# A change to a kernel

A Trainium2 kernel in raw Bass for eight cores. Each change is traced through the code before it is run; then its result is given, and at the end why.

## The inputs

From the reference program:

~~~python
D_MODEL = 1024
BATCH = 8
SEQ = 2048
DEPTH = 1
DEC_BATCH = 128
DEC_SEQ = 8
PAST_LEN = 16384
MIX_WIDTH = D_MODEL
RET_HEADS = 4
RET_DK = (MIX_WIDTH // 2) // RET_HEADS
RET_DV = RET_DK
RET_W = RET_HEADS * RET_DK
HG_HEADS = 4
HG_DK = (MIX_WIDTH - RET_W) // HG_HEADS
HG_DV = HG_DK
HG_W = HG_HEADS * HG_DK
IN_COLS = 4 * RET_W + 4 * HG_W
D_FF = 4 * D_MODEL
CHUNK = 64
ROPE_BASE = 10000.0
NORM_EPS = 1e-6
def setup_inputs(seed: int = 0) -> dict:
    key = jax.random.key(seed)
    ks = jax.random.split(key, 16)
    f32 = jnp.float32
    nrm = lambda k, shape, s: jax.random.normal(k, shape, f32) * s
    return {
        "x_prompt": nrm(ks[0], (BATCH, SEQ, D_MODEL), 1.0),
        "x_sample": nrm(ks[1], (DEC_BATCH, DEC_SEQ, D_MODEL), 1.0),
        "state_ret": nrm(ks[2], (DEPTH, DEC_BATCH, RET_HEADS, RET_DK, RET_DV), 0.3),
        "state_hgrn": nrm(ks[3], (DEPTH, DEC_BATCH, HG_HEADS, HG_DK, HG_DV), 0.3),
        "norm_mix_w": 1.0 + nrm(ks[4], (DEPTH, D_MODEL), 0.02),
        "w_in": nrm(ks[5], (DEPTH, D_MODEL, IN_COLS), D_MODEL ** -0.5),
        "ret_norm_w": 1.0 + nrm(ks[6], (DEPTH, RET_DV), 0.02),
        "hgrn_norm_w": 1.0 + nrm(ks[7], (DEPTH, HG_DV), 0.02),
        "lb_logits": nrm(ks[8], (DEPTH + 1, HG_W), 0.5),
        "w_out": nrm(ks[9], (DEPTH, MIX_WIDTH, D_MODEL), MIX_WIDTH ** -0.5),
        "norm_ffn_w": 1.0 + nrm(ks[10], (DEPTH, D_MODEL), 0.02),
        "w_up": nrm(ks[11], (DEPTH, D_MODEL, D_FF), D_MODEL ** -0.5),
        "w_down": nrm(ks[12], (DEPTH, D_FF, D_MODEL), D_FF ** -0.5),
        "final_norm_w": 1.0 + nrm(ks[13], (D_MODEL,), 0.02),
    }
~~~

## The kernel

This version passes the check below. Parts that the changes do not touch are left out, as marked.

~~~python
import numpy as np
import ml_dtypes
from contextlib import ExitStack
import concourse.bass as bass
import concourse.mybir as mybir
from concourse.bass_utils import run_bass_kernel_spmd
F32 = mybir.dt.float32
BF16 = mybir.dt.bfloat16
AF = mybir.ActivationFunctionType
ALU = mybir.AluOpType
AX = mybir.AxisListType
NCORES = 8
NT = 17
D = 1024
DFF = 4096
EPS = 1e-6
SCALE = 128.0 ** -0.5
GAM = [1.0 - 2.0 ** (-5.0 - h) for h in range(4)]
ROW = 2048
GAP = 64
SBUF_BASE = 16640
SBUF_END = 229344
CB_ORDER = (5, 4, 3, 7, 0, 1, 2, 6)
LOAD_ORDER = (5, 4, 0, 1, 2, 6, 3, 7)
CAST_ACT = (5, 7, 9, 11, 13)
BLOCKS = [[0, 1, 2], [3, 4, 5], [6, 7, 8], [9, 10, 11], [12, 13, 14], [15, 16]]
NB = len(BLOCKS)
NPIECE = 16 * NB
NR = 6
SAMPLE = (1, 2, 3, 4)
class Places:
    def __init__(self, nc, at):
        self.nc = nc
        self.at = at
    def __call__(self, name, shape, dtype):
        n = 4 if dtype == F32 else 2
        for s in shape:
            n *= s
        t = self.nc.alloc_sbuf_tensor_at(name, [128] + list(shape), dtype, offset=self.at)
        self.at += (n + 63) // 64 * 64
        assert self.at <= SBUF_END, (name, self.at)
        return t[tuple(slice(None) for _ in range(len(shape) + 1))]
def bc_mid(ap2, n):
    return ap2.unsqueeze(1).broadcast_to([128, n, ap2.shape[1]])
def bc_last(ap2, n):
    return ap2.unsqueeze(2).broadcast_to([128, ap2.shape[1], n])
def heads(ap2):
    return ap2.rearrange("p (h d) -> p h d", h=4)
def build_nc():
    nc = bass.Bass("TRN2", target_bir_lowering=False)
    def din(name, shape, dt=F32):
        return nc.dram_tensor(name, list(shape), dt, kind="ExternalInput").ap()
    def dout(name, shape, dt=F32):
        return nc.dram_tensor(name, list(shape), dt, kind="ExternalOutput").ap()
# ... lines 55 to 76 left out
    wu_s = nc.dram_tensor("wu_s", [8, 128, 8, 512], BF16, kind="Internal").ap()
    wd_s = nc.dram_tensor("wd_s", [8, 128, 4, 1024], BF16, kind="Internal").ap()
    wo_s = nc.dram_tensor("wo_s", [128, 8, 1024], BF16, kind="Internal").ap()
    with ExitStack() as ctx:
        A = Places(nc, SBUF_BASE)
# ... lines 82 to 154 left out
        def q_of(j, h):
            return qtT[0][:, h, :] if j == 16 else qtP[j // 2 % 2][:, h, j % 2, :]
        def k_of(j, h):
            return ktT[:, h, :] if j == 16 else ktP[j // 2 % 2][:, h, j % 2, :]
        def half_heads(bufs, i):
            return bufs[i // 2 % 2][:, 2 * (i % 2):2 * (i % 2) + 2, :, :].rearrange("p h i t -> p (h i t)")
        A2 = Places(nc, at_ogT)
        S0f = [A2(f"S0f{k}", [8, 128], F32) for k in range(3)]
# ... lines 163 to 182 left out
        ps = [ctx.enter_context(nc.psum_tensor(f"ps{k}", [128, 512], F32))[:, :] for k in range(8)]
        def PS4(k):
            return heads(ps[k])
        def PST(k):
            return ps[k].bitcast(BF16).rearrange("p (k t) -> p k t", k=8)
        RING = (0, 1, 2)
        T0, T1, RA, RU, RO = 3, 4, 5, 6, 7
        def sem(name):
            return ctx.enter_context(nc.semaphore(name))
# ... lines 192 to 225 left out
        a_e2 = sem("a_e2")
        v_qtT = sem("v_qtT")
        v_ktT = sem("v_ktT")
        g_qrot = sem("g_qrot")
        g_ktm = sem("g_ktm")
# ... lines 231 to 309 left out
        NCST = 3
        FREE = {5: a_tanh, 4: a_silq, 3: a_gate, 7: a_gateh, 0: v_rotq, 1: v_rotk, 2: v_vp, 6: a_vph}
        ORDER = [(cb, i) for cb in LOAD_ORDER for i in range(2)]
        STEP = {}
# ... lines 314 to 324 left out
        EARLY = 6
        OP_BANKS = [[RING[(len(ORDER) + 2 * l + half) % 3] for half in range(2)] for l in range(3)]
        def up_bank(b, f):
            return (f + 2) % 6 if b in SAMPLE else f % 8
        def tr_bank(b, l):
            return (3, 5, 7)[l] if b == 0 else 7
        NEXT = ({0: (("out", 0),), 2: (("tr", 0), ("out", 1)), 4: (("tr", 1), ("out", 2)), 6: (("tr", 2),)},
                {1: (("out", 0),), 2: (("out", 1),), 3: (("tr", 0), ("out", 2)), 4: (("tr", 1),), 6: (("tr", 2),)})
        AFTER = ((1, 2, 3), (2, 3, 3))
        LATE = ((0, 0, 0), (0, 1, 1))
        block = ctx.enter_context(nc.Block())
        @block.sync
        def _(sp):
            def load_consts(pairs, done):
                for dst, src in pairs:
                    sp.dma_start(out=dst, in_=src).then_inc(done, 16)
            def load_x_mixer(i):
                if i >= 2:
                    sp.wait_ge(v_h, i - 1)
                sp.dma_start(out=xt[i % 2], in_=x[i]).then_inc(d_x[i % 2], 16)
            def load_win(n):
                if n >= 4:
                    done = [k for k in range(n - 3) if (k in CAST_ACT) == (n - 4 in CAST_ACT)]
                    sp.wait_ge(a_win if n - 4 in CAST_ACT else v_win, len(done))
                sp.dma_start(out=wf[n % 4], in_=w_in[LOAD_ORDER[n // 2], :, 4 * (n % 2):4 * (n % 2) + 4, :]).then_inc(d_wf[n % 4], 16)
            def load_cs(p):
                if p >= 2:
                    sp.wait_ge(v_rotk, 2 * p - 2)
                sp.dma_start(out=cs[p % 2], in_=cs_d[p]).then_inc(d_cs[p % 2], 16)
# ... lines 354 to 381 left out
            def load_state(u):
                h, half = u // 2 % 4, u % 2
                src = (sret, shg)[u // 8]
                if u >= 4:
                    sp.wait_ge(d_s1[u % 4], 16 * (u // 4))
                elif u == 3:
                    sp.wait_ge(d_st, 32)
                else:
                    sp.wait_ge(p_pm, 2 * u + 2)
                sp.dma_start(out=S0f[u % 4], in_=src[h, half]).then_inc(d_s0[u % 4], 16)
            def store_state(u):
                h, half = u // 2 % 4, u % 2
                dst = (srs, shs)[u // 8]
                if u < 8:
                    sp.wait_ge(a_s1, u + 1)
                else:
                    sp.wait_ge(v_s1, u - 7)
                sp.dma_start(out=dst[h, half], in_=S0f[u % 4]).then_inc(d_s1[u % 4], 16)
            def uses(b, l):
                return sum(len(BLOCKS[k]) > l for k in range(b % 2, b + 1, 2))
            def load_x(b, l):
                if l < len(BLOCKS[b]):
                    if b >= 2:
                        sp.wait_ge(d_y[b % 2][l], 16 * uses(b - 2, l))
                    sp.dma_start(out=Xb[b % 2][:, l, :], in_=x[BLOCKS[b][l]]).then_inc(d_xb[b % 2][l], 16)
            def store_y(b, l):
                if l < len(BLOCKS[b]):
                    sp.wait_ge(v_y, first[b] + l + 1)
                    sp.dma_start(out=y[BLOCKS[b][l]], in_=Xb[b % 2][:, l, :]).then_inc(d_y[b % 2][l], 16)
# ... lines 411 to 427 left out
            for n in range(NPIECE):
# ... lines 429 to 432 left out
                elif n == 5:
                    sp.wait_ge(p_hT, NT)
                    sp.wait_ge(v_ktT, NT)
                elif n == 8:
                    sp.wait_ge(d_std, 16 * 8)
# ... lines 438 to 474 left out
        def _(g):
# ... lines 476 to 487 left out
            def stage(n):
                if n < 8:
                    g.dma_start(out=wu_s[n].rearrange("p (a k) n -> p a (k n)", a=2), in_=w_up[n, :, :, 0:ROW]).then_inc(d_stu, 16)
                elif n == 8:
                    g.dma_start(out=wo_s.rearrange("p (a k) n -> p a (k n)", a=4), in_=w_out[:, :, 0:ROW]).then_inc(d_sto, 16)
                elif n < 17:
                    g.dma_start(out=wd_s[n - 9].rearrange("p (a f) n -> p a (f n)", a=2), in_=w_down[n - 9, :, :, 0:ROW]).then_inc(d_std, 16)
            def rotated(i, first, second, dst):
                rv = rt[first], rt[second]
                x_cos = rv[0].rearrange("p (h two) d -> p h two d", two=2)
                x_sin = rv[1].rearrange("p (h two) d -> p h two d", two=2)
                dv = dst.rearrange("p h (two d) -> p h two d", two=2)
                g.tensor_tensor(out=dv[:, :, 0, :], in0=x_cos[:, :, 0, :], in1=x_sin[:, :, 1, :], op=ALU.subtract)
                return g.tensor_tensor(out=dv[:, :, 1, :], in0=x_sin[:, :, 0, :], in1=x_cos[:, :, 1, :], op=ALU.add)
            def decayed_cs(i):
                if i == 0:
                    g.wait_ge(d_gt, 16)
                g.wait_ge(d_cs[i // 2 % 2], 16 * (i // 4 + 1))
                if i >= 1:
                    g.wait_ge(v_rotq, i)
                tab = cs[i // 2 % 2][:, :, i % 2, :].unsqueeze(2).broadcast_to([128, 2, 4, 64])
                pw = gtab[:, 0 if i < 16 else 1, 2, :].unsqueeze(1).unsqueeze(3).broadcast_to([128, 2, 4, 64])
                g.tensor_tensor(out=qtab, in0=tab, in1=pw, op=ALU.mult).then_inc(g_qtab, 1)
            def rotated_q(i):
                g.wait_ge(v_rotq, i + 1)
                if i >= 2:
                    g.wait_ge(p_qk, i - 1)
                rotated(i, 0, 1, qrot[i % 2]).then_inc(g_qrot, 1)
            def rotated_k(i):
                g.wait_ge(v_rotk, i + 1)
                if i >= 2:
                    g.wait_ge(p_ur, i - 1)
                rotated(i, 2, 3, ktm[i % 2]).then_inc(g_ktm, 1)
            def decayed_ret(j):
                g.wait_ge(v_Sr, j + 1)
                g.tensor_tensor(out=Sr, in0=Sr, in1=bc_last(gtab[:, 0, 1, :], 128), op=ALU.mult).then_inc(g_Sr, 1)
            def decayed_hg(j, c):
                g.wait_ge(v_Sh, 2 * j + c + 1)
                last = lastP[j // 2 % 2][:, :, j % 2, c:c + 1]
                g.tensor_tensor(out=Sh, in0=Sh, in1=last.broadcast_to([128, 4, 128]), op=ALU.mult).then_inc(g_Sh, 1)
            def normed_ret(j):
                g.wait_ge(v_t1r, j + 1)
                g.wait_ge(a_rr, j + 1)
                g.tensor_tensor(out=ogT[:, j, 0:4, :], in0=heads(t1r), in1=heads(rsr),
                                op=ALU.mult).then_inc(g_ogr, 1)
            def normed_hg(j):
                g.wait_ge(v_t1h, j + 1)
                g.wait_ge(a_rh, j + 1)
                g.tensor_tensor(out=ogT[:, j, 4:8, :], in0=heads(t1h), in1=heads(rsh),
                                op=ALU.mult).then_inc(g_ogh, 1)
# ... lines 538 to 562 left out
            def normed_sample(s):
                h = 2 * (s % 2)
                g.wait_ge(v_t1s, s + 1)
                g.wait_ge(a_rs, s + 1)
                g.tensor_tensor(out=ogT[:, NT - 1, 4 * (s // 2) + h:4 * (s // 2) + h + 2, :], in0=heads(t1r)[:, 0:2, :],
                                in1=heads(rsr)[:, 0:2, :], op=ALU.mult).then_inc(g_ogs, 1)
# ... lines 569 to 578 left out
                g.tensor_tensor(out=Vexp[u % 2][:, 4 * k:4 * k + 4, :], in0=bc_last(rowm[:, s0:s0 + 4], 128),
                                in1=bc_mid(src[:, h, :], 4), op=ALU.mult).then_inc(g_vx, 1)
            for b in range(NB):
                n = 128 * len(BLOCKS[b])
                if b in SAMPLE:
                    u0 = 4 * SAMPLE.index(b)
                    expanded(u0, 0)
                    expanded(u0, 1)
                for f in range(1, 32, 2):
                    m = 32 * b + f
                    g.wait_ge(a_rl, m + 1)
                    if b >= 1:
                        if f < 28:
                            g.wait_ge(p_q, 7 * (b - 1) + f // 4 + 1)
                        else:
                            g.wait_ge(p_dn, first[b])
                    g.tensor_tensor(out=aT[:, f, 0:n], in0=rl[m % 4][:, 0:n], in1=rl[m % 4][:, 0:n],
                                    op=ALU.mult).then_inc(g_aT, 1)
                    if b in SAMPLE and f < 24 and f % 4 == 3:
                        expanded(u0 + f // 8 + 1, f // 4 % 2)
                if b in SAMPLE:
                    normed_sample(SAMPLE.index(b))
        @block.tensor
        def _(pe):
            def proj(cb, i):
                bank = bank_of[i, cb]
                n = CB_ORDER.index(cb)
                if i == 0:
                    m = 2 * LOAD_ORDER.index(cb) + 2
                    acts = len([k for k in CAST_ACT if k < m])
                    pe.wait_ge(v_win, m - acts)
                    if acts:
                        pe.wait_ge(a_win, acts)
                if cb == 5:
                    pe.wait_ge(a_hT, min(i // 2 * 2 + 2, NT))
                if (cb, i) in last_use:
                    cb0, i0 = last_use[cb, i]
                    pe.wait_ge(FREE[cb0], i0 + 1)
                if cb in (3, 4, 5, 7) and i < 16:
                    for k in range(2):
                        h = 2 * (i % 2) + k
                        for kc in range(8):
                            mm = pe.matmul(ps[bank][:, 256 * k:256 * k + 256].rearrange("p (i t) -> p i t", i=2),
                                           lhsT=win[n][:, kc, h * 128:(h + 1) * 128], rhs=hT[:, i // 2 * 2:i // 2 * 2 + 2, kc, :],
                                           start=kc == 0, stop=kc == 7)
                elif cb in (3, 4, 5, 7):
                    for h in range(4):
                        for kc in range(8):
                            mm = pe.matmul(PS4(bank)[:, h, :], lhsT=win[n][:, kc, h * 128:(h + 1) * 128], rhs=hT[:, i, kc, :],
                                           start=kc == 0, stop=kc == 7)
                else:
                    for kc in range(8):
                        mm = pe.matmul(ps[bank], lhsT=hT[:, i, kc, :], rhs=win[n][:, kc, :],
                                       start=kc == 0, stop=kc == 7)
                mm.then_inc(p_cb[cb], 1)
            def h_transposes(i):
                pe.wait_ge(v_h, i + 1)
                if i >= 1:
                    pe.wait_ge(a_hT, i)
                if i >= 4:
                    pe.wait_ge(v_qkT, i - 3)
                for kc in range(8):
                    mm = pe.transpose(out=PST(T0)[:, kc, :], in_=hbf[i % 2][:, kc * 128:(kc + 1) * 128], identity=ident)
                mm.then_inc(p_hT, 1)
            def qk_transposes(j):
                pe.wait_ge(g_qrot, j + 1)
                pe.wait_ge(g_ktm, j + 1)
                pe.wait_ge(a_hT, min(j + 4, NT))
                for h in range(4):
                    pe.transpose(out=PST(T0)[:, h, :], in_=qrot[j % 2][:, h, :], identity=ident)
                for h in range(4):
                    mm = pe.transpose(out=PST(T0)[:, 4 + h, :], in_=ktm[j % 2][:, h, :], identity=ident)
                mm.then_inc(p_qk, 1)
            def kt_transposes(j):
                pe.wait_ge(v_ktT, j + 1)
                if j >= 1:
                    pe.wait_ge(a_lh, j)
                for h in range(4):
                    mm = pe.transpose(out=PST(T1)[:, h, :], in_=k_of(j, h), identity=ident)
                mm.then_inc(p_kt, 1)
            def scores_ret(j):
                pe.wait_ge(v_qkT, j + 1)
                if j >= 1:
                    pe.wait_ge(v_ATh, j)
                for h in range(4):
                    mm = pe.matmul(PS4(RA)[:, h, :], lhsT=qkT[:, 4 + h, :], rhs=qkT[:, h, :], start=True, stop=True)
                mm.then_inc(p_Ar, 1)
            def scores_hg(j):
                pe.wait_ge(v_qtT, j + 1)
                pe.wait_ge(v_ktT, j + 1)
                pe.wait_ge(v_ATm, j + 1)
                for h in range(4):
                    mm = pe.matmul(PS4(RA)[:, h, :], lhsT=k_of(j, h), rhs=q_of(j, h), start=True, stop=True)
                mm.then_inc(p_Ah, 1)
            def update_ret(j):
                pe.wait_ge(v_vp, j + 1)
                if j >= 1:
                    pe.wait_ge(v_Sh, 2 * j)
                for h in range(4):
                    mm = pe.matmul(PS4(RU)[:, h, :], lhsT=ktm[j % 2][:, h, :], rhs=vp[j % 2][:, h, :], start=True, stop=True)
                mm.then_inc(p_ur, 1)
            def out_ret(j):
                pe.wait_ge(v_ATm, j + 1)
                if j >= 1:
                    pe.wait_ge(a_Sbr, j)
                    pe.wait_ge(v_t1h, j)
                for h in range(4):
                    pe.matmul(PS4(RO)[:, h, :], lhsT=vp[j % 2][:, h, :], rhs=ATm[:, h, :], start=True, stop=False)
                    mm = pe.matmul(PS4(RO)[:, h, :], lhsT=Sbr[:, h, :], rhs=qkT[:, h, :], start=False, stop=True)
                mm.then_inc(p_or, 1)
            def update_hg(j, c):
                if c == 0:
                    pe.wait_ge(v_ktmh, 2 * j + 1)
                    pe.wait_ge(a_vph, j + 1)
                    pe.wait_ge(v_Sr, j + 1)
                else:
                    pe.wait_ge(v_ktmh, 2 * j + 2)
                    pe.wait_ge(v_Sh, 2 * j + 1)
                for h in range(4):
                    mm = pe.matmul(PS4(RU)[:, h, :], lhsT=ktz[c][:, h, :], rhs=vph[j % 2][:, h, :], start=True, stop=True)
                mm.then_inc((p_u1, p_u2)[c], 1)
            def out_hg(j):
                pe.wait_ge(v_ATh, j + 1)
                pe.wait_ge(v_t1r, j + 1)
                pe.wait_ge(a_Sbh, 2 * j + 1)
                for h in range(4):
                    pe.matmul(PS4(RO)[:, h, :], lhsT=vph[j % 2][:, h, :], rhs=ATh[:, h, :], start=True, stop=False)
                    pe.matmul(PS4(RO)[:, h, 0:64], lhsT=Sbh[1][:, h, :], rhs=q_of(j, h)[:, 0:64], start=False, stop=False)
                    mm = pe.matmul(PS4(RO)[:, h, 64:128], lhsT=Sbh[0][:, h, :], rhs=q_of(j, h)[:, 64:128], start=False, stop=True)
                mm.then_inc(p_oh, 1)
            def sums_ret(j):
                pe.wait_ge(a_sqr, j + 1)
                pe.wait_ge(v_ktmh, 2 * j + 2)
                pe.matmul(ps[T1], lhsT=ones, rhs=sqr, start=True, stop=True).then_inc(p_ssr, 1)
            def sums_hg(j):
                pe.wait_ge(a_sqh, j + 1)
                pe.wait_ge(a_lr, j + 1)
                pe.matmul(ps[T1], lhsT=ones, rhs=sqh, start=True, stop=True).then_inc(p_ssh, 1)
            pe.wait_ge(d_c0, 16 * 3)
            pe.wait_ge(g_init, 6)
            h_transposes(0)
            h_transposes(1)
            for cb, i in ORDER[0:16]:
                proj(cb, i)
                if (cb, i) == (6, 1):
                    h_transposes(2)
                elif (cb, i) == (3, 1):
                    h_transposes(3)
            for s in range(2, 17):
                j = s - 2
                units = STEP[s]
                proj(*units[0])
                qk_transposes(j)
                proj(*units[1])
                kt_transposes(j)
                scores_ret(j)
                proj(*units[2])
                scores_hg(j)
                update_ret(j)
                proj(*units[3])
                out_ret(j)
                update_hg(j, 0)
                proj(*units[4])
# ... lines 742 to 752 left out
            def up_freed(m):
                pe.wait_ge(a_rl, m + 1)
# ... lines 755 to 791 left out
            def h2_transposes(b, l):
# ... lines 793 to 802 left out
                if b >= 1:
                    pe.wait_ge(v_x1, min(first[b] + AFTER[b - 1 in SAMPLE][l], first[b + 1]))
                for kc in range(8):
                    mm = pe.transpose(out=PST(tr_bank(b, l))[:, kc, :], in_=h2[t % 2][:, kc * 128:(kc + 1) * 128], identity=ident)
                mm.then_inc(p_h2T, 1)
            def sample_out(u):
# ... lines 809 to 813 left out
                O = PS4(6)[:, h, :]
# ... lines 815 to 822 left out
            def sample_update(u, k):
                h = u // 2 % 4
                pe.wait_ge(g_vx, 2 * u + k + 1)
                if u % 4 or k:
                    pe.wait_ge(v_us, 2 * u + k)
                pe.matmul(ps[7], lhsT=(ktm[0] if u < 8 else ktmh)[:, h, :], rhs=Vexp[u % 2][:, 4 * k:4 * k + 4, :],
                          start=True, stop=True).then_inc(p_us, 1)
            def sample_sums(s):
                pe.wait_ge(v_us, 8 * s + 8)
                pe.wait_ge(a_sqs, s + 1)
                sq = (sqr if s < 2 else sqh)[:, 0:256]
                pe.matmul(ps[7][:, 0:256], lhsT=ones, rhs=sq, start=True, stop=True).then_inc(p_sss, 1)
# ... lines 835 to 973 left out
        def _(v):
# ... lines 975 to 980 left out
            def normed(i):
                v.wait_ge(a_ss1, i + 1)
                if i >= 2:
                    v.wait_ge(p_hT, i - 1)
                v.tensor_scalar(out=hbf[i % 2], in0=xt[i % 2], scalar1=ss1[:, i % 2, :], scalar2=None,
                                op0=ALU.mult).then_inc(v_h, 1)
            def cast_win(n):
                v.wait_ge(d_wf[n % 4], 16 * (n // 4 + 1))
                for k in range(4):
                    kc = 4 * (n % 2) + k
                    op = v.tensor_scalar(out=win[CB_ORDER.index(LOAD_ORDER[n // 2])][:, kc, :], in0=wf[n % 4][:, k, :],
                                         scalar1=nmixT[:, kc:kc + 1], scalar2=None, op0=ALU.mult)
                op.then_inc(v_win, 1)
            def copy_qkT(j):
                v.wait_ge(p_qk, j + 1)
                if j >= 1:
                    v.wait_ge(p_or, j)
                v.tensor_copy(out=qkT, in_=PST(T0)).then_inc(v_qkT, 1)
            def copy_ktz(j, c):
                v.wait_ge(p_kt, j + 1)
                if j >= 1:
                    v.wait_ge((p_u1, p_u2)[c], j)
                r = slice(64 * c, 64 * c + 64)
                v.tensor_copy(out=ktz[c][r], in_=PST(T1)[r, 0:4, :]).then_inc(v_ktmh, 1)
            def copy_ktmh():
                v.wait_ge(p_kt, NT)
                v.wait_ge(p_u1, 16)
                v.tensor_copy(out=ktmh, in_=PST(T1)[:, 0:4, :]).then_inc(v_ktmh, 1)
            def mask_ret(j):
                v.wait_ge(p_Ar, j + 1)
                mk = 0 if j < 16 else 2
                v.tensor_tensor(out=ATm, in0=PS4(RA), in1=bc_mid(masks[:, mk, :], 4), op=ALU.mult).then_inc(v_ATm, 1)
            def mask_hg(j):
                v.wait_ge(p_Ah, j + 1)
                if j >= 1:
                    v.wait_ge(p_oh, j)
                mk = 1 if j < 16 else 3
                v.tensor_tensor(out=ATh, in0=PS4(RA), in1=bc_mid(masks[:, mk, :], 4), op=ALU.mult).then_inc(v_ATh, 1)
            def state_ret(j):
                v.wait_ge(p_ur, j + 1)
                if j >= 1:
                    v.wait_ge(g_Sr, j)
                    v.wait_ge(a_Sbr, j)
                v.tensor_tensor(out=Sr, in0=Sr, in1=PS4(RU), op=ALU.add).then_inc(v_Sr, 1)
            def state_hg(j, c):
                n = 2 * j + c
                v.wait_ge((p_u1, p_u2)[c], j + 1)
                if n >= 1:
                    v.wait_ge(g_Sh, n)
                    v.wait_ge(a_Sbh, n)
                v.tensor_tensor(out=Sh, in0=Sh, in1=PS4(RU), op=ALU.subtract).then_inc(v_Sh, 1)
            def gated_ret(j):
                v.wait_ge(a_sqr, j + 1)
                v.wait_ge(a_gate, j // 2 * 2 + 2)
                if j >= 1:
                    v.wait_ge(g_ogr, j)
                v.scalar_tensor_tensor(out=heads(t1r), in0=PS4(RO), scalar=nwT[:, 0:1], in1=gateP[j // 2 % 2][:, :, j % 2, :],
                                       op0=ALU.mult, op1=ALU.mult).then_inc(v_t1r, 1)
            def gated_hg(j):
                v.wait_ge(a_sqh, j + 1)
                v.wait_ge(a_gateh, j // 2 * 2 + 2)
                if j >= 1:
                    v.wait_ge(g_ogh, j)
                v.scalar_tensor_tensor(out=heads(t1h), in0=PS4(RO), scalar=nwT[:, 1:2], in1=gatehP[j // 2 % 2][:, :, j % 2, :],
                                       op0=ALU.mult, op1=ALU.mult).then_inc(v_t1h, 1)
            def rotary(i, cb):
                bank = bank_of[i, cb]
                r0 = 0 if cb == 0 else 2
                v.wait_ge(p_cb[cb], i + 1)
                if i >= 1:
                    v.wait_ge(g_qrot if cb == 0 else g_ktm, i)
                if cb == 0:
                    v.wait_ge(g_qtab, i + 1)
                    pv = ps[bank].rearrange("p (h two d) -> p h two d", h=4, two=2)
                    for k in range(2):
                        op = v.tensor_tensor(out=rt[k].rearrange("p (h two) d -> p h two d", two=2), in0=pv,
                                             in1=qtab[:, k].unsqueeze(2).broadcast_to([128, 4, 2, 64]), op=ALU.mult)
                    op.then_inc(v_rotq, 1)
                    return
                v.wait_ge(d_cs[i // 2 % 2], 16 * (i // 4 + 1))
                tab = cs[i // 2 % 2]
                pv = ps[bank].rearrange("p (h d) -> p h d", h=8)
                v.tensor_tensor(out=rt[r0], in0=pv, in1=bc_mid(tab[:, 0, i % 2, :], 8), op=ALU.mult)
                v.tensor_tensor(out=rt[r0 + 1], in0=pv, in1=bc_mid(tab[:, 1, i % 2, :], 8),
                                op=ALU.mult).then_inc(v_rotk, 1)
            def decay(i):
                v.wait_ge(a_tanh, i + 1)
                b1 = B1[i % 2]
                for k in range(4 if i == 16 else 2):
                    h = k if i == 16 else 2 * (i % 2) + k
                    c = slice(128 * k, 128 * k + 128) if i == 16 else slice(256 * k, 256 * k + 256)
                    op = v.tensor_scalar(out=b1[:, c], in0=b1[:, c], scalar1=homl[:, h:h + 1],
                                         scalar2=lbh[:, h:h + 1], op0=ALU.mult, op1=ALU.add)
                op.then_inc(v_f, 1)
            def scan(i):
                v.wait_ge(a_ln, i + 1)
                if i >= 2:
                    v.wait_ge(v_ktT, i - 1)
                    v.wait_ge(a_e2, i - 1)
                v.tensor_tensor_scan(out=B3[i % 2], data0=scanm[:, 0 if i < 16 else 1, :], data1=B2[i % 2], initial=0.0,
                                     op0=ALU.mult, op1=ALU.add).then_inc(v_scan, 1)
            def kt_qt(i):
                v.wait_ge(a_e2, i + 1)
                if i < 16 and i >= 4:
                    v.wait_ge(p_Ah, i // 2 * 2 - 2)
                v.scalar_tensor_tensor(out=ktT.rearrange("p h t -> p (h t)") if i == 16 else half_heads(ktP, i), in0=B1[i % 2],
                                       scalar=-1.0, in1=B3[i % 2], op0=ALU.add, op1=ALU.mult).then_inc(v_ktT, 1)
                v.wait_ge(a_silq, i + 1)
                if i < 16 and i >= 4:
                    v.wait_ge(p_oh, i // 2 * 2 - 2)
                v.scalar_tensor_tensor(out=qtT[0].rearrange("p h t -> p (h t)") if i == 16 else half_heads(qtP, i), in0=B4[i % 2],
                                       scalar=SCALE, in1=B2[i % 2], op0=ALU.mult, op1=ALU.mult).then_inc(v_qtT, 1)
            def values_ret(i):
                v.wait_ge(p_cb[2], i + 1)
                if i >= 2:
                    v.wait_ge(p_ur, i - 1)
                v.tensor_tensor(out=vp[i % 2], in0=PS4(bank_of[i, 2]), in1=bc_last(gtab[:, 0 if i < 16 else 1, 0, :], 128),
                                op=ALU.mult).then_inc(v_vp, 1)
            v.wait_ge(v_lb, 3)
            normed(0)
            cast_win(0)
            normed(1)
            cast_win(1)
            cast_win(2)
            decay(0)
            cast_win(3)
            decay(1)
            cast_win(4)
            cast_win(6)
            v.wait_ge(g_scanm, 3)
            scan(0)
            rotary(0, 0)
            scan(1)
            cast_win(8)
            rotary(1, 0)
            kt_qt(0)
            rotary(0, 1)
            kt_qt(1)
            cast_win(10)
            rotary(1, 1)
            normed(2)
            v.wait_ge(d_gt, 16)
            values_ret(0)
            cast_win(12)
            values_ret(1)
            normed(3)
            cast_win(14)
            cast_win(15)
            v.wait_ge(d_cst, 16 * NCST)
            v.wait_ge(g_pad, 2)
            for s in range(2, 17):
                j = s - 2
                first_half = s % 2 == 0
                copy_qkT(j)
                if first_half:
                    decay(s)
                mask_ret(j)
                copy_ktz(j, 0)
                if first_half and s < 16:
                    decay(s + 1)
                mask_hg(j)
                state_ret(j)
                copy_ktz(j, 1)
                state_hg(j, 0)
                if s == 2:
                    normed(4)
                gated_ret(j)
                scan(s)
                rotary(s, 0)
                kt_qt(s)
                rotary(s, 1)
                state_hg(j, 1)
                values_ret(s)
                gated_hg(j)
                if s + 3 < NT:
                    normed(s + 3)
            def gated_sample(s):
                h = 2 * (s % 2)
                v.wait_ge(a_sqs, s + 1)
                v.wait_ge(p_us, 8 * s + 8)
                v.wait_ge(a_gate if s < 2 else a_gateh, NT)
                v.scalar_tensor_tensor(out=t1r[:, 0:256], in0=ps[6][:, 128 * h:128 * h + 256],
                                       scalar=nwT[:, s // 2:s // 2 + 1], in1=(gate if s < 2 else gateh)[0][:, 128 * h:128 * h + 256],
                                       op0=ALU.mult, op1=ALU.mult).then_inc(v_t1s, 1)
            def sample_states(u, k):
                h, half = u // 2 % 4, u % 2
                v.wait_ge(d_s0[u % 4], 16 * (u // 4 + 1))
                v.wait_ge(a_s0b, u + 1)
                v.wait_ge(p_us, 2 * u + k + 1)
                st = S0f[u % 4][:, 4 * k:4 * k + 4, :]
                v.tensor_tensor(out=st, in0=st, in1=PS4(7), op=ALU.add if u < 8 else ALU.subtract).then_inc(v_us, 1)
                if u >= 8 and k == 1:
                    v.wait_ge(v_us, 2 * u + 2)
                    evec = heads(B2[0])[:, h, :].rearrange("p (j e) -> p j e", e=8)[:, 8 * half:8 * half + 8, 7]
                    v.tensor_tensor(out=S0f[u % 4], in0=S0f[u % 4], in1=bc_last(evec, 128), op=ALU.mult).then_inc(v_s1, 1)
            def residual(b, l):
                t = first[b] + l
                xb = Xb[b % 2][:, l, :]
                if b >= 1:
                    v.wait_ge(p_pm, t + 1)
                v.wait_ge(d_xb[b % 2][l], 16 * sum(len(BLOCKS[k]) > l for k in range(b % 2, b + 1, 2)))
                for half in range(2):
                    xh = xb[:, half * 512:(half + 1) * 512]
                    if b == 0 and half == 0:
                        v.wait_ge(p_ph, l + 1)
                    if half == 1:
                        v.wait_ge(p_pm, t + 1)
                    op = v.tensor_tensor(out=xh, in0=xh, in1=ps[OP_BANKS[l][half] if b == 0 else 6 + half], op=ALU.add)
                    if b == 0 and half == 0:
                        op.then_inc(v_xh, 1)
                op.then_inc(v_x1, 1)
            def normed_residual(b, l):
                t = first[b] + l
                v.wait_ge(a_ss2, t + 1)
                if t >= 2:
                    v.wait_ge(p_h2T, t - 1)
                v.scalar_tensor_tensor(out=h2[t % 2], in0=Xb[b % 2][:, l, :], scalar=ss2[:, t % 2, :], in1=nffn,
                                       op0=ALU.mult, op1=ALU.mult).then_inc(v_h2, 1)
            def squared_relu(b, f):
                m = 32 * b + f
                n = 128 * len(BLOCKS[b])
                v.wait_ge(a_rl, m + 1)
                if b >= 1:
                    if f < 28:
                        v.wait_ge(p_q, 7 * (b - 1) + f // 4 + 1)
                    else:
                        v.wait_ge(p_dn, first[b])
                v.tensor_tensor(out=aT[:, f, 0:n], in0=rl[m % 4][:, 0:n], in1=rl[m % 4][:, 0:n],
                                op=ALU.mult).then_inc(v_aT, 1)
            def result(b, l):
                t = first[b] + l
                xb = Xb[b % 2][:, l, :]
                v.wait_ge(p_dn, t + 1)
                for half in range(2):
                    xh = xb[:, half * 512:(half + 1) * 512]
                    op = v.tensor_tensor(out=xh, in0=xh, in1=ps[2 * l + half], op=ALU.add)
                op.then_inc(v_x2, 1)
            def normed_result(b, l):
                t = first[b] + l
                xb = Xb[b % 2][:, l, :]
                v.wait_ge(a_ss3, t + 1)
                v.scalar_tensor_tensor(out=xb, in0=xb, scalar=ss3[:, t % 2, :], in1=nfin,
                                       op0=ALU.mult, op1=ALU.mult).then_inc(v_y, 1)
            def normed_result_half(b, l, half):
                t = first[b] + l
                xh = Xb[b % 2][:, l, 512 * half:512 * half + 512]
                if half == 0:
                    v.wait_ge(a_ss3, t + 1)
                op = v.scalar_tensor_tensor(out=xh, in0=xh, scalar=ss3[:, t % 2, :], in1=nfin[:, 512 * half:512 * half + 512],
                                            op0=ALU.mult, op1=ALU.mult)
                if half == 1:
                    op.then_inc(v_y, 1)
# ... lines 1233 to 1302 left out
        def _(a):
            cnt = [0]
            def rstd(ss, n, done):
                cnt[0] += 1
                a.activation(out=ss, in_=ss, func=AF.Ln, scale=1.0 / n, bias=epst[:, 0:1]).then_inc(a_c, 1)
                a.wait_ge(a_c, cnt[0])
                a.activation(out=ss, in_=ss, func=AF.Exp, scale=-0.5).then_inc(done, 1)
            def square_x(i):
                a.wait_ge(d_x[i % 2], 16 * (i // 2 + 1))
                if i >= 2:
                    a.wait_ge(p_hT, i - 1)
                    a.wait_ge(v_h, i - 1)
                cnt[0] += 1
                a.activation(out=hbf[i % 2], in_=xt[i % 2], func=AF.Square, accum_out=ss1[:, i % 2, :]).then_inc(a_c, 1)
                a.wait_ge(a_c, cnt[0])
                rstd(ss1[:, i % 2, :], D, a_ss1)
            def copy_hT(i):
                a.wait_ge(p_hT, i + 1)
                a.activation(out=hT[:, i, :, :], in_=PST(T0), func=AF.Copy).then_inc(a_hT, 1)
            def cast_win(n):
                a.wait_ge(d_wf[n % 4], 16 * (n // 4 + 1))
                for k in range(4):
                    kc = 4 * (n % 2) + k
                    op = a.activation(out=win[CB_ORDER.index(LOAD_ORDER[n // 2])][:, kc, :], in_=wf[n % 4][:, k, :], func=AF.Copy,
                                      scale=nmixT[:, kc:kc + 1])
                op.then_inc(a_win, 1)
            def tanh_f(i):
                a.wait_ge(p_cb[5], i + 1)
                if i >= 2:
                    a.wait_ge(v_ktT, i - 1)
                a.activation(out=B1[i % 2], in_=ps[bank_of[i, 5]], func=AF.Tanh, scale=0.5).then_inc(a_tanh, 1)
            def silu_q(i):
                a.wait_ge(p_cb[4], i + 1)
                if i >= 2:
                    a.wait_ge(v_qtT, i - 1)
                a.activation(out=B4[i % 2], in_=ps[bank_of[i, 4]], func=AF.Silu).then_inc(a_silq, 1)
            def silu_g(i):
                a.wait_ge(p_cb[3], i + 1)
                if i < 16 and i >= 4:
                    a.wait_ge(v_t1r, i // 2 * 2 - 2)
                a.activation(out=gate[0] if i == 16 else half_heads(gateP, i), in_=ps[bank_of[i, 3]], func=AF.Silu).then_inc(a_gate, 1)
            def silu_gh(i):
                a.wait_ge(p_cb[7], i + 1)
                if i < 16 and i >= 4:
                    a.wait_ge(v_t1h, i // 2 * 2 - 2)
                a.activation(out=gateh[0] if i == 16 else half_heads(gatehP, i), in_=ps[bank_of[i, 7]], func=AF.Silu).then_inc(a_gateh, 1)
            def log_f(i):
                a.wait_ge(v_f, i + 1)
                if i >= 2:
                    a.wait_ge(v_qtT, i - 1)
                a.activation(out=B2[i % 2], in_=B1[i % 2], func=AF.Ln).then_inc(a_ln, 1)
            def exp_f(i):
                a.wait_ge(v_scan, i + 1)
                if i < 16:
                    if i >= 4:
                        a.wait_ge(g_Sh, 4 * (i // 2) - 4)
                    ends = B3[i % 2].rearrange("p (h i c t) -> p h i c t", h=2, i=2, c=2)[:, :, :, :, 63]
                    a.activation(out=lastP[i // 2 % 2][:, 2 * (i % 2):2 * (i % 2) + 2, :, :], in_=ends, func=AF.Exp)
                a.activation(out=B2[i % 2], in_=B3[i % 2], func=AF.Exp).then_inc(a_e1, 1)
                a.wait_ge(a_e1, i + 1)
                a.activation(out=B3[i % 2], in_=B3[i % 2], func=AF.Exp, scale=-1.0).then_inc(a_e2, 1)
            def copy_vph(i):
                a.wait_ge(p_cb[6], i + 1)
                if i >= 2:
                    a.wait_ge(p_oh, i - 1)
                    a.wait_ge(p_u2, i - 1)
                a.activation(out=vph[i % 2], in_=PS4(bank_of[i, 6]), func=AF.Copy).then_inc(a_vph, 1)
            def square_ret(j):
                a.wait_ge(p_or if j < 16 else p_os, j + 1 if j < 16 else 8)
                if j >= 1:
                    a.wait_ge(p_ssr, j)
                a.activation(out=sqr, in_=ps[RO if j < 16 else 6], func=AF.Square).then_inc(a_sqr, 1)
            def square_hg(j):
                a.wait_ge(p_oh if j < 16 else p_os, j + 1 if j < 16 else 16)
                if j >= 1:
                    a.wait_ge(p_ssh, j)
                a.activation(out=sqh, in_=ps[RO if j < 16 else 6], func=AF.Square).then_inc(a_sqh, 1)
            def rstd_ret(j):
                a.wait_ge(p_ssr, j + 1)
                if j >= 1:
                    a.wait_ge(g_ogr, j)
                a.activation(out=rsr, in_=ps[T1 if j < 16 else 7], func=AF.Ln, scale=1.0 / 128, bias=epst[:, 0:1]).then_inc(a_lr, 1)
                a.wait_ge(a_lr, j + 1)
                a.activation(out=rsr, in_=rsr, func=AF.Exp, scale=-0.5).then_inc(a_rr, 1)
            def rstd_hg(j):
                a.wait_ge(p_ssh, j + 1)
                if j >= 1:
                    a.wait_ge(g_ogh, j)
                a.activation(out=rsh, in_=ps[T1 if j < 16 else 7], func=AF.Ln, scale=1.0 / 128, bias=epst[:, 0:1]).then_inc(a_lh, 1)
                a.wait_ge(a_lh, j + 1)
                a.activation(out=rsh, in_=rsh, func=AF.Exp, scale=-0.5).then_inc(a_rh, 1)
            def cast_ret(j):
                a.wait_ge(g_Sr, j + 1)
                a.wait_ge(p_or, j + 1)
                a.activation(out=Sbr, in_=Sr, func=AF.Copy).then_inc(a_Sbr, 1)
            def cast_hg(j, c):
                a.wait_ge(g_Sh, 2 * j + c + 1)
                if c == 1:
                    a.wait_ge(p_oh, j + 1)
                elif j >= 1:
                    a.wait_ge(p_oh, j)
                a.activation(out=Sbh[c], in_=Sh, func=AF.Copy).then_inc(a_Sbh, 1)
            a.wait_ge(v_lb, 1)
            a.preload_act_table_set("silu_and_others")
            a.activation(out=lb, in_=lb, func=AF.Tanh, scale=0.5).then_inc(a_lb, 1)
            a.wait_ge(g_init, 6)
            a.wait_ge(v_lb, 3)
            a.preload_act_table_set("natural_log_exp_and_others")
            square_x(0)
            square_x(1)
            copy_hT(0)
            copy_hT(1)
            a.preload_act_table_set("silu_and_others")
            tanh_f(0)
            tanh_f(1)
            cast_win(5)
            silu_q(0)
            silu_q(1)
            a.preload_act_table_set("natural_log_exp_and_others")
            log_f(0)
            log_f(1)
            cast_win(7)
            exp_f(0)
            cast_win(9)
            exp_f(1)
            square_x(2)
            cast_win(11)
            square_x(3)
            copy_vph(0)
            copy_vph(1)
            cast_win(13)
            copy_hT(2)
            a.preload_act_table_set("silu_and_others")
            silu_g(0)
            silu_g(1)
            copy_hT(3)
            silu_gh(0)
            silu_gh(1)
            for s in range(2, 17):
                j = s - 2
                if s > 2:
                    copy_vph(s - 1)
                    a.preload_act_table_set("silu_and_others")
                if s == 16:
                    tanh_f(16)
                    cast_hg(j - 1, 1)
                    silu_q(16)
                    silu_g(16)
                    silu_gh(16)
                else:
                    one, other = (tanh_f, silu_q) if s % 2 == 0 else (silu_g, silu_gh)
                    i = s // 2 * 2
                    one(i)
                    if j >= 1:
                        cast_hg(j - 1, 1)
                    one(i + 1)
                    other(i)
                    other(i + 1)
                a.preload_act_table_set("natural_log_exp_and_others")
                if s == 2:
                    square_x(4)
                square_ret(j)
                cast_ret(j)
                log_f(s)
                cast_hg(j, 0)
                if 2 < s < NT - 2:
                    copy_hT(s + 2)
                exp_f(s)
                square_hg(j)
                rstd_ret(j)
                if s == 2:
                    copy_hT(4)
                if s + 3 < NT:
                    square_x(s + 3)
                rstd_hg(j)
            copy_vph(16)
            cast_hg(14, 1)
            def sample_cast(u):
                a.wait_ge(d_s0[u % 4], 16 * (u // 4 + 1))
                if u >= 2:
                    a.wait_ge(p_os, u - 1)
                else:
                    a.wait_ge(g_ogr, 16)
                    a.wait_ge(g_ogh, 16)
                if u >= 4 and u % 4 == 0:
                    a.wait_ge(g_ogs, u // 4)
                a.activation(out=S0b[u % 2], in_=S0f[u % 4], func=AF.Copy).then_inc(a_s0b, 1)
            def square_sample(s):
                h = 2 * (s % 2)
                a.wait_ge(p_os, 4 * s + 4)
                a.activation(out=(sqr if s < 2 else sqh)[:, 0:256], in_=ps[6][:, 128 * h:128 * h + 256], func=AF.Square).then_inc(a_sqs, 1)
            def rstd_sample(s):
                a.wait_ge(p_sss, s + 1)
                a.activation(out=rsr[:, 0:256], in_=ps[7][:, 0:256], func=AF.Ln, scale=1.0 / 128.0, bias=epst).then_inc(a_ls, 1)
                a.wait_ge(a_ls, s + 1)
                a.activation(out=rsr[:, 0:256], in_=rsr[:, 0:256], func=AF.Exp, scale=-0.5).then_inc(a_rs, 1)
            def sample_decay(u):
                a.wait_ge(v_us, 2 * u + 2)
                a.activation(out=S0f[u % 4], in_=S0f[u % 4], func=AF.Copy, scale=GAM[u // 2] ** 8).then_inc(a_s1, 1)
            def norm2(b, l):
                t = first[b] + l
                a.wait_ge(v_x1, t + 1)
                if t >= 2:
                    a.wait_ge(p_h2T, t - 1)
                    a.wait_ge(v_h2, t - 1)
                cnt[0] += 1
                a.activation(out=h2[t % 2], in_=Xb[b % 2][:, l, :], func=AF.Square, accum_out=ss2[:, t % 2, :]).then_inc(a_c, 1)
                a.wait_ge(a_c, cnt[0])
                rstd(ss2[:, t % 2, :], D, a_ss2)
            def copy_h2T(b, l):
                t = first[b] + l
                a.wait_ge(p_h2T, t + 1)
                if b >= 1:
                    a.wait_ge(p_up, 32 * b)
                a.activation(out=h2T[:, :, l * 128:(l + 1) * 128], in_=PST(tr_bank(b, l)), func=AF.Copy).then_inc(a_h2T, 1)
            def relu(b, f):
                m = 32 * b + f
                n = 128 * len(BLOCKS[b])
                a.wait_ge(p_up, m + 1)
                if m >= 4:
                    a.wait_ge(g_aT if f % 2 else v_aT, (m - 4) // 2 + 1)
                a.activation(out=rl[m % 4][:, 0:n], in_=ps[up_bank(b, f)][:, 0:n], func=AF.Relu).then_inc(a_rl, 1)
            def norm3(b, l):
                t = first[b] + l
                a.wait_ge(v_x2, t + 1)
                if t >= 2:
                    a.wait_ge(v_y, t - 1)
                cnt[0] += 1
                a.activation(out=sq3, in_=Xb[b % 2][:, l, :], func=AF.Square, accum_out=ss3[:, t % 2, :]).then_inc(a_c, 1)
                a.wait_ge(a_c, cnt[0])
                rstd(ss3[:, t % 2, :], D, a_ss3)
            norm2(0, 0)
            square_ret(15)
            norm2(0, 1)
            cast_hg(15, 0)
            copy_h2T(0, 0)
            rstd_ret(15)
            square_hg(15)
            copy_h2T(0, 1)
            rstd_hg(15)
            norm2(0, 2)
            copy_h2T(0, 2)
            for b in range(NB):
                if b in SAMPLE:
                    s = SAMPLE.index(b)
                    sample_cast(4 * s)
                for f in range(32):
                    relu(b, f)
                    if b in SAMPLE:
                        if f in (1, 9, 17):
                            norm3(b - 1, f // 8)
                    elif b >= 1 and f in (1, 5, 9) and f // 4 < len(BLOCKS[b - 1]):
                        norm3(b - 1, f // 4)
                    if b in SAMPLE:
                        u = 4 * s + f // 8
                        if f % 8 == 4 and u < 4 * s + 3:
                            sample_cast(u + 1)
                        if s < 2 and f % 8 == 2 and f >= 8:
                            sample_decay(u - 1)
                        if f == 28:
                            square_sample(s)
                if b in SAMPLE:
                    if s < 2:
                        sample_decay(4 * s + 3)
                    rstd_sample(s)
                if b + 1 < NB:
                    if b in SAMPLE:
                        norm2(b + 1, 0)
                        for l in range(1, len(BLOCKS[b + 1])):
                            norm2(b + 1, l)
                            copy_h2T(b + 1, l - 1)
                        copy_h2T(b + 1, len(BLOCKS[b + 1]) - 1)
                    else:
                        for l in range(len(BLOCKS[b + 1])):
                            norm2(b + 1, l)
                            copy_h2T(b + 1, l)
            norm3(NB - 1, 0)
            xl = Xb[(NB - 1) % 2][:, 1, :]
            a.wait_ge(v_xl, 1)
            a.activation(out=sq3[:, 0:512], in_=xl[:, 0:512], func=AF.Square, accum_out=ssl[:, 0:1]).then_inc(a_sl, 1)
            a.wait_ge(v_x2, NT)
            a.activation(out=sq3[:, 512:1024], in_=xl[:, 512:1024], func=AF.Square, accum_out=ssl[:, 1:2]).then_inc(a_sl, 1)
            a.wait_ge(a_sl, 2)
            a.wait_ge(v_sl, 1)
            a.activation(out=ssl[:, 1:2], in_=ssl[:, 1:2], func=AF.Ln, scale=1.0 / D, bias=ssl[:, 0:1]).then_inc(a_sl, 1)
            a.wait_ge(a_sl, 3)
            a.activation(out=ssl[:, 1:2], in_=ssl[:, 1:2], func=AF.Exp, scale=-0.5).then_inc(a_sl, 1)
            a.wait_ge(a_sl, 4)
            a.wait_ge(v_yl, 1)
            a.activation(out=xl[:, 0:512], in_=yl[:, 0:512], func=AF.Copy, scale=ssl[:, 1:2]).then_inc(a_yh, 1)
    return nc
def _consts():
    f32 = np.float32
    half = 64
    inv_freq = (f32(10000.0) ** (-(np.arange(half, dtype=f32)) / f32(half))).astype(f32)
    pos = np.zeros((128, NT), dtype=f32)
    for i in range(16):
        pos[:, i] = i * 128 + np.arange(128)
    pos[:, 16] = 16384 + (np.arange(128) % 8)
    ang = (pos[:, :, None] * inv_freq[None, None, :]).astype(f32)
    cs = np.stack([np.cos(ang).astype(f32), np.sin(ang).astype(f32)], axis=1)
    gam = np.array(GAM, dtype=np.float64)
    lg = np.log(gam)
    gtab = np.zeros((128, 2, 3, 4), dtype=f32)
    p = np.arange(128)
    for kind, j in ((0, p), (1, p % 8)):
        gtab[:, kind, 0, :] = np.exp(-(j[:, None] + 1) * lg[None, :]) * SCALE
        gtab[:, kind, 2, :] = np.exp((j[:, None] + 1) * lg[None, :])
    gtab[:, 0, 1, :] = np.exp(128 * lg)[None, :]
    gtab[:, 1, 1, :] = np.exp(8 * lg)[None, :]
# ... lines 1613 to 1622 left out
    bf = ml_dtypes.bfloat16
    return {
        "ident": np.eye(128, dtype=f32).astype(bf),
        "cs": np.ascontiguousarray(np.pad(cs, ((0, 0), (0, 0), (0, 1), (0, 0))).reshape(128, 2, 9, 2, 64).transpose(2, 0, 1, 3, 4)),
# ... lines 1627 to 1630 left out
_NC_CACHE = {}
def kernel(x_prompt, x_sample, state_ret, state_hgrn, norm_mix_w, w_in, ret_norm_w, hgrn_norm_w,
# ... lines 1633 to 1672 left out
    hg_s = np.concatenate([joined(r["shs"]) for r in rs], axis=0)[None]
    return (y_prompt.astype(f32), y_sample.astype(f32), ret_p.astype(f32), hg_p.astype(f32),
            ret_s.astype(f32), hg_s.astype(f32))
~~~

## The check

Each version is built for the chip and then run in the instruction-level simulator with its race detector on. The run must end, and the outputs must be finite and agree with the reference within bounds. A version can fail by a data race, a semaphore race, a deadlock, NaN or inf, wrong values, a read of memory that it has not written, or a refusal by the build. The simulator fills memory that was never written with NaN and refuses most reads of bytes that still belong to an earlier tile.

## Change 1, to the kernel above

~~~diff
--- before.py
+++ after.py
@@ -649,8 +649,10 @@
                 for h in range(4):
                     mm = pe.transpose(out=PST(T0)[:, 4 + h, :], in_=ktm[j % 2][:, h, :], identity=ident)
                 mm.then_inc(p_qk, 1)
+            def pair_end(j):
+                return min(j // 2 * 2 + 2, NT)
             def kt_transposes(j):
-                pe.wait_ge(v_ktT, j + 1)
+                pe.wait_ge(v_ktT, pair_end(j))
                 if j >= 1:
                     pe.wait_ge(a_lh, j)
                 for h in range(4):
@@ -664,8 +666,8 @@
                     mm = pe.matmul(PS4(RA)[:, h, :], lhsT=qkT[:, 4 + h, :], rhs=qkT[:, h, :], start=True, stop=True)
                 mm.then_inc(p_Ar, 1)
             def scores_hg(j):
-                pe.wait_ge(v_qtT, j + 1)
-                pe.wait_ge(v_ktT, j + 1)
+                pe.wait_ge(v_qtT, pair_end(j))
+                pe.wait_ge(v_ktT, pair_end(j))
                 pe.wait_ge(v_ATm, j + 1)
                 for h in range(4):
                     mm = pe.matmul(PS4(RA)[:, h, :], lhsT=k_of(j, h), rhs=q_of(j, h), start=True, stop=True)
@@ -1145,12 +1147,12 @@
                 if s == 2:
                     normed(4)
                 gated_ret(j)
+                rotary(s, 0)
                 scan(s)
-                rotary(s, 0)
-                kt_qt(s)
                 rotary(s, 1)
                 state_hg(j, 1)
                 values_ret(s)
+                kt_qt(s)
                 gated_hg(j)
                 if s + 3 < NT:
                     normed(s + 3)
@@ -1377,11 +1379,12 @@
                 if j >= 1:
                     a.wait_ge(p_ssh, j)
                 a.activation(out=sqh, in_=ps[RO if j < 16 else 6], func=AF.Square).then_inc(a_sqh, 1)
-            def rstd_ret(j):
+            def log_ret(j):
                 a.wait_ge(p_ssr, j + 1)
                 if j >= 1:
                     a.wait_ge(g_ogr, j)
                 a.activation(out=rsr, in_=ps[T1 if j < 16 else 7], func=AF.Ln, scale=1.0 / 128, bias=epst[:, 0:1]).then_inc(a_lr, 1)
+            def root_ret(j):
                 a.wait_ge(a_lr, j + 1)
                 a.activation(out=rsr, in_=rsr, func=AF.Exp, scale=-0.5).then_inc(a_rr, 1)
             def rstd_hg(j):
@@ -1468,8 +1471,9 @@
                 if 2 < s < NT - 2:
                     copy_hT(s + 2)
                 exp_f(s)
+                log_ret(j)
                 square_hg(j)
-                rstd_ret(j)
+                root_ret(j)
                 if s == 2:
                     copy_hT(4)
                 if s + 3 < NT:
@@ -1536,7 +1540,8 @@
             norm2(0, 1)
             cast_hg(15, 0)
             copy_h2T(0, 0)
-            rstd_ret(15)
+            log_ret(15)
+            root_ret(15)
             square_hg(15)
             copy_h2T(0, 1)
             rstd_hg(15)
~~~

### Trace

1. The diff, in order.
 - New helper `pair_end(j) = min(j // 2 * 2 + 2, NT)`. `kt_transposes` waits `v_ktT >= pair_end(j)` instead of `j + 1` (reads `ktP`/`ktT`, writes T1 = bank 4).
 - `scores_hg` waits `v_qtT` and `v_ktT` at `pair_end(j)` (reads `ktP`, `qtP`, writes RA = bank 5).
 - DVE loop: `rotary(s, 0)` goes ahead of `scan(s)`; `kt_qt(s)` goes from between the two rotaries to after `values_ret(s)` (`rt`, `qtab`, `B1`–`B4`, `ktP`, `qtP`; `v_rotq`, `v_scan`, `v_ktT`, `v_qtT`).
 - `rstd_ret` is split into `log_ret` and `root_ret` (`rsr`, bank 4, `a_lr`, `a_rr`).
 - ACT loop: `log_ret(j)` goes ahead of `square_hg(j)`, `root_ret(j)` after it. The tail calls `log_ret(15)`, `root_ret(15)` back to back.

2. `pair_end` values: j = 0, 1 give 2; j = 6, 7 give 8; j = 14, 15 give 16; j = 16 gives min(18, 17) = 17. Exactly 17 `kt_qt` calls are made (0, 1, then s = 2..16), each adding 1 to `v_ktT` and `v_qtT`, so every target is reachable.

3. Does the raised wait match what is read? `half_heads(ktP, i)` selects buffer `i // 2 % 2`, heads `2 * (i % 2)` and the next, for both chunks of the pair. `kt_qt(6)` writes heads 0–1 of chunks 6 and 7; `kt_qt(7)` writes heads 2–3. `k_of(6, h)` over four heads therefore needs both, and `pair_end(6) = 8` names both. j = 16 uses separate `ktT` and `qtT[0]`, complete at 17. `out_hg(j)` reads `q_of` after `scores_hg` on the same PE instruction stream, which has already passed the wait.

4. Can the raised wait form a cycle? In step s, j = s − 2. Even s = 8: j = 6 needs 8, supplied by `kt_qt(7)`, the late part of step 7. Odd s = 9: j = 7 needs 8, also done. First trip s = 2 needs 2, from the prologue. Last, s = 16: j = 14 needs 16, from `kt_qt(15)`. The wait always refers to the previous DVE step.

5. What can delay `kt_qt(s)` in its new place? Before it come `rotary(s, 1)`, `state_hg(j, 1)` and `values_ret(s)`. Do any of these need `v_ktT` or `v_qtT` at s + 1? `state_hg(j, 1)` waits `p_u2`; `update_hg(j, 1)` waits `v_ktmh` 2j+2 and `v_Sh` 2j+1, both from earlier DVE work. `values_ret(s)` waits `p_cb[2]` and `p_ur` s − 1 = j + 1, from `update_ret(j)`. `state_hg` also waits `g_Sh` 2j+1 and `a_Sbh` 2j+1; `cast_hg(j, 0)` precedes `exp_f(s)` on ACT. ACT's largest requirements on this side are `tanh_f(s+1)` with `v_ktT >= s` and `silu_q(s+1)` with `v_qtT >= s`, met in step s − 1. No printed wait in step s asks for s + 1.

 The projection order inside `STEP` is left out. A total of 136 units, less 16 in the prologue, leaves 120, eight for each of 15 steps; where (2, s) falls is not printed.

6. `kt_qt(s)`'s own waits: `a_e2` s + 1 comes from `exp_f(s)`, which needs `scan(s)`, now earlier in the same DVE queue. `a_silq` s + 1 comes at the even step. `p_oh` for s = 8 is 6, i.e. `out_hg(5)`, step 7; for s = 9 it is also 6. All behind.

7. Does `rotary(s, 0)` ahead of `scan(s)` close a loop? It waits `p_cb[0]` s + 1, `g_qrot` s and `g_qtab` s + 1. A loop needs one of those to lie behind `exp_f(s)` or what follows it on ACT, such as `log_ret(j)`, `square_hg(j)`, `root_ret(j)`, `rstd_hg(j)`. On PE, what waits for these is `sums_hg(j)` (`a_sqh`, `a_lr`) and `kt_transposes(j+1)` (`a_lh`), the second being a step later. If proj (0, s) were issued after `sums_hg(j)`, a cycle would appear. Five units are printed before the unseen tail; the position of (0, s) among eight and of `sums_hg` lies in left-out lines. On Pool, `normed_ret(j)` waits `a_rr` j + 1; whether `decayed_cs(s)` precedes it lies in the left-out Pool loop. No printed line places either one wrongly; this stays an open, unproved risk.

8. Ring banks: does the new order starve PE? `FREE` uses `v_rotq`, `v_rotk`, `v_vp` and ACT counters, never `v_ktT`. `v_rotq` is raised before the scan and `v_rotk`, `v_vp` before `kt_qt`, so on the DVE queue these releases no longer sit behind `kt_qt`'s wait for `exp_f`.

9. Later `kt_qt`: does any overwriting of its inputs depend on the old order?
 - `B1`: `tanh_f(i)` waits `v_ktT` i − 1, so `kt_qt(i−2)` read it.
 - `B2`: `log_f(i)` waits `v_qtT` i − 1.
 - `B3`: `scan(i)` waits `v_ktT` i − 1 and `a_e2` i − 1.
 - `B4`: `silu_q(i)` waits `v_qtT` i − 1.
 
 All are explicit counts on `kt_qt`, not on a neighbour. For i = 9 they ask for 8, i.e. `kt_qt(7)`, the previous user of parity 1.

10. Outputs: `kt_qt(4)` rewrites `ktP[0]` after `p_Ah` 2 and `qtP[0]` after `p_oh` 2, so chunks 0 and 1 are consumed. `kt_transposes(1)` precedes `scores_hg(1)` on PE, and the Trainium skill's TensorE page has matmuls start and complete in program order, so `p_Ah` covers that read as well. After the loop, sync's `n == 5` waits `v_ktT` NT: that count now lies behind strictly more DVE work than before. Other overlay guards are in left-out lines.

11. `rotary(s, 0)` writes `rt[0]`, `rt[1]` after `g_qrot` s, so Pool has finished reading the previous pair; `scan` shares no buffer with it. Its input `qtab` is guarded by `g_qtab`.

12. ACT split. `log_ret(j)` waits `p_ssr` j + 1. Does it now block `square_hg(j)` on which `sums_hg(j)` depends? `sums_ret` waits `a_sqr` (raised before `exp_f`) and `v_ktmh` 2j+2 (DVE before the rotaries). `sums_hg(j)` requires `a_lr` j + 1, which itself requires `sums_ret(j)`, so `sums_ret` must already precede `sums_hg` on PE in any terminating order. `out_hg(j)` needs `v_ATh`, `v_t1r` and `a_Sbh`, all ahead of `log_ret`. `gated_hg(j)` waits `a_sqh`; its `v_t1h` is awaited by `out_ret(j+1)`, next step. No loop closes.

13. Bank 4 and `rsr`: `kt_transposes(j)` waits `a_lh` j; `sums_ret` waits `v_ktmh` 2j+2, so both `copy_ktz` reads finished; `sums_hg` waits `a_lr` j + 1, so `log_ret` has read it. `square_hg` reads bank 7 instead. `log_ret` overwrites `rsr` after `g_ogr` j, and `root_ret` waits `a_lr` j + 1 before reading; `normed_ret` waits `a_rr`. `square_hg` in between touches `sqh` only. Counts of `a_lr` and `a_rr` remain one per j, through `log_ret(15)`, `root_ret(15)`. No `rstd_ret` call survives in the printed lines.

14. Bank 7: `square_ret` and then `gated_ret` (via `a_sqr`) read `out_ret`'s result before `out_hg` waits `v_t1r`; `square_hg` and then `gated_hg` (via `a_sqh`) read `out_hg`'s, and `out_ret(j+1)` waits `v_t1h`. Unchanged by the split. Operands, shapes and dtypes of all moved instructions are unchanged.

15. Weighing. No race, wrong value or illegal operand was found. The riskiest new access is PE's read of all four heads of `ktP` for an even chunk while `kt_qt` runs later; `pe.wait_ge(v_ktT, pair_end(j))` orders it. The remaining danger is a cycle through unseen `STEP`, PE-tail or Pool order involving `rotary(s, 0)`; nothing printed shows it. The forecast is a pass.

Verdict before the run: it passes the check (chance of passing: 84 in 100).

### Result

The version passed the check. It also gave the right result on a Trainium2 chip.

## Why change 1 passed

A near version failed with a data race:

~~~text
RaceCondition: Single-core race (core 0)
READ(ktP1_119) without proper synchronization with prior op WRITE(ktP1_119) which is DVE instruction #111, but this READ is only synchronized with DVE instructions through #110.
Prior Instruction I-8805 : DVE TensorScalarPtr out=[dt.bfloat16@ktP1_119_set+512:[[1024, 128], [1, 512]]] in=[dt.float32@B1_1_95_set:[[512, 128], [1, 512]], -1, dt.float32@B3_1_101_set:[[512, 128], [1, 512]]] op0=AluOpType.add reverse0=False op1=AluOpType.mult reverse1=False apply_transpose=False is_tensor_scalar_addr=False is_scalar_tensor_tensor=True is_tensor_tensor_scan=False negate_second_output=False  update:S[v_ktT]++1
[cut]
~~~

From that version to this one:

~~~diff
--- before.py
+++ after.py
@@ -650,6 +650,8 @@
                     mm = pe.transpose(out=PST(T0)[:, 4 + h, :], in_=ktm[j % 2][:, h, :], identity=ident)
                 mm.then_inc(p_qk, 1)
+            def pair_end(j):
+                return min(j // 2 * 2 + 2, NT)
             def kt_transposes(j):
-                pe.wait_ge(v_ktT, j + 1)
+                pe.wait_ge(v_ktT, pair_end(j))
                 if j >= 1:
                     pe.wait_ge(a_lh, j)
@@ -665,6 +667,6 @@
                 mm.then_inc(p_Ar, 1)
             def scores_hg(j):
-                pe.wait_ge(v_qtT, j + 1)
-                pe.wait_ge(v_ktT, j + 1)
+                pe.wait_ge(v_qtT, pair_end(j))
+                pe.wait_ge(v_ktT, pair_end(j))
                 pe.wait_ge(v_ATm, j + 1)
                 for h in range(4):
~~~

The weakest place is PE's read of an even chunk. `half_heads` makes each `kt_qt(i)` write two heads for both chunks of a pair, so all four heads of chunk 2 need `kt_qt(3)`, which `j + 1` = 3 does not name. `pe.wait_ge(v_ktT, pair_end(j))` asks for 4; `scores_hg` asks the same of `v_qtT`.

The near version lacks only these waits. Its message names a `v_ktT` write at `ktP1_119_set+512` from `B1_1_95`: heads 2 and 3, odd `i`. The printed DVE instructions put `kt_qt(3)`'s first write at 108; three more in the left-out opening (likely, since `v_lb` reaches 3) make it #111 and `values_ret(3)` #110. On that count PE was ordered up to `values_ret(3)` and no further. The reader is likely `kt_transposes(2)`, the first read; the message is cut before it.

In the kernel before the change, `kt_qt(s)` stood ahead of `rotary(s, 1)` and `values_ret(s)`, so PE's bank releases through `FREE` (`v_rotk`, `v_vp`) likely covered it by accident; `STEP` is left out. Moving `kt_qt` behind `values_ret` removed that cover. The rule, from code and message: the reader must be ordered after the last instruction that writes any bytes read, and a wait that counts only an earlier one does not do that.

The trace in hindsight. The forecast was right, and steps 3 and 15 decided it: both heads-halves must be counted, and `pair_end` does so. Step 4, "The wait always refers to the previous DVE step", is false for odd s: at s = 9 the target 8 is met by `kt_qt(7)`, two steps back. Step 8, "these releases no longer sit behind `kt_qt`'s wait", is false for `v_rotq`: `rotary(s, 0)` already preceded `kt_qt(s)`. Step 9, "All are explicit counts on `kt_qt`", is false for `a_e2`, which counts `exp_f`; the `v_ktT` count beside it suffices. None of these affects the verdict. Steps 5, 7 and 10 left doubts on unseen `STEP`, the PE tail, Pool order and overlays; the pass and the right chip result settle the cycle doubt for this build. The trace did not say what had covered the old `j + 1` wait.

To carry over. When a producer that fills part of a paired buffer is moved later on its queue, check that each reader's wait counts the last producer of all the bytes it reads, not merely its own index, because a later instruction's semaphore may have been covering the gap.
